# A change to a kernel

A Trainium2 kernel in raw Bass. Each change is traced through the code before it is run; then its result is given, and at the end why.

## The inputs

From the reference program:

~~~python
D_MODEL = 1024
BATCH = 1
SEQ = 128
DEPTH = 1
DEC_BATCH = 1
DEC_SEQ = 1024
PAST_LEN = 128
GRID_W = 64
CONV_WIDTH = D_MODEL // 2
MLSTM_HEADS = 4
MLSTM_DH = (D_MODEL // 2) // MLSTM_HEADS
MLSTM_W = MLSTM_HEADS * MLSTM_DH
MLSTM_CHUNK = 64
N_DIRS = 2
IN_COLS = 3 * CONV_WIDTH + 4 * MLSTM_W + 2 * N_DIRS * MLSTM_HEADS
PEER_HEADS = 8
PEER_DQ = 256
PEER_NKEYS = 128
PEER_N = PEER_NKEYS * PEER_NKEYS
PEER_TOPK = 16
PEER_BLOCK = 128
EPS = 1e-6
kernel_name = 'hymba_shortconv_bimlstm_peer_dit_step'
_drawn_inputs = setup_inputs
def setup_inputs(seed: int = 0) -> dict:
    key = jax.random.key(seed)
    ks = jax.random.split(key, 24)
    nrm = jax.random.normal
    D = D_MODEL
    f = jnp.float32
    return {
        'x_prompt': nrm(ks[0], (BATCH, SEQ, D), f),
        'x_sample': nrm(ks[1], (DEC_BATCH, DEC_SEQ, D), f),
        'state_C': 0.5 * nrm(ks[2], (DEC_BATCH, DEPTH, N_DIRS, MLSTM_HEADS, MLSTM_DH, MLSTM_DH), f),
        'state_n': 0.5 * nrm(ks[3], (DEC_BATCH, DEPTH, N_DIRS, MLSTM_HEADS, MLSTM_DH), f),
        'state_m': nrm(ks[4], (DEC_BATCH, DEPTH, N_DIRS, MLSTM_HEADS), f),
        'c': nrm(ks[5], (DEC_BATCH, D), f),
        'c_ctx': nrm(ks[6], (D,), f),
        'w_ada': 0.5 * D ** -0.5 * nrm(ks[7], (DEPTH, D, 6 * D), f),
        'b_ada': 0.01 * nrm(ks[8], (DEPTH, 6 * D), f),
        'g_norm1': 1.0 + 0.01 * nrm(ks[9], (DEPTH, D), f),
        'w_in': D ** -0.5 * nrm(ks[10], (DEPTH, D, IN_COLS), f),
        'b_igate': 0.1 * nrm(ks[11], (DEPTH, N_DIRS, MLSTM_HEADS), f),
        'b_fgate': 3.0 + 0.1 * nrm(ks[12], (DEPTH, N_DIRS, MLSTM_HEADS), f),
        'conv_w': 3.0 ** -0.5 * nrm(ks[13], (DEPTH, 3, CONV_WIDTH), f),
        'conv_b': 0.01 * nrm(ks[14], (DEPTH, CONV_WIDTH), f),
        'g_mlstm': 1.0 + 0.01 * nrm(ks[15], (DEPTH, MLSTM_HEADS, MLSTM_DH), f),
        'w_out': D ** -0.5 * nrm(ks[16], (DEPTH, D, D), f),
        'g_norm2': 1.0 + 0.01 * nrm(ks[17], (DEPTH, D), f),
        'peer_wq': D ** -0.5 * nrm(ks[18], (DEPTH, D, PEER_HEADS * PEER_DQ), f),
        'peer_k1': (PEER_DQ // 2) ** -0.5 * nrm(ks[19], (DEPTH, PEER_NKEYS, PEER_DQ // 2), f),
        'peer_k2': (PEER_DQ // 2) ** -0.5 * nrm(ks[20], (DEPTH, PEER_NKEYS, PEER_DQ // 2), f),
        'peer_u': D ** -0.5 * nrm(ks[21], (DEPTH, PEER_N, D), f),
        'peer_v': 0.3 * nrm(ks[22], (DEPTH, PEER_N, D), f),
        'g_final': 1.0 + 0.01 * nrm(ks[23], (D,), f),
    }
def setup_inputs(seed=0):
    import zlib
    import numpy as np
    out = dict(_drawn_inputs(seed))
    spreads = {}
    factors = {'state_C': 33.956,
     'state_n': 51.495,
     'state_m': 22.08,
     'g_norm1': 2.841,
     'conv_b': 44.738,
     'g_mlstm': 64.0,
     'g_norm2': 60.64,
     'g_final': 32.042}
    for name, (base, spread) in spreads.items():
        noise = np.random.default_rng([zlib.crc32(name.encode()), seed]).standard_normal(out[name].shape)
        drawn = base * np.exp(spread * noise) if base else spread * noise
        out[name] = __import__('jax').numpy.asarray(drawn.astype(out[name].dtype))
    for name, factor in factors.items():
        out[name] = (out[name] * factor).astype(out[name].dtype)
    return out
~~~

## The kernel

This version passes the check below. Parts that the changes do not touch are left out, as marked.

~~~python
from contextlib import ExitStack
import concourse.bass as bass
from concourse import mybir
ALU = mybir.AluOpType
ACT = mybir.ActivationFunctionType
F32 = mybir.dt.float32
U32 = mybir.dt.uint32
X = mybir.AxisListType.X
P = 128
D = 1024
KC = D // P
NT = 9
TOK = NT * P
BANK = 512
HEADS = 4
DH = 128
GRID = 64
PH = 8
TOPK = 16
KEYS = 128
EPS = 1e-6
LOW = -1.0e30
DROPPED = -3.0e38
KINDS = 7
CG, XG, BG, Q, K, V, OG = range(KINDS)
SPANS = [(0, 512), (512, 1024), (1024, TOK)]
def carry_wait(nc, t, engine):
    spot = t["carry"]
    if engine == "act":
        nc.scalar.copy(spot[:, 0:1], t["ident"][:, 0:1])
    elif engine == "pool":
        return nc.gpsimd.tensor_tensor(spot[:, 1:2], t["ident"][:, 0:1], t["ident"][:, 0:1], ALU.add)
    else:
        nc.vector.memset(spot[:, 2:3], 0.0)
def modulation_stage(nc, ctx, t, ident, hT, started):
    PIECES, SLOTS = 12, 4
    FIRST = 2 * D // BANK
    FULL, MODS = 2, 3
    ROWS = 3 * 32 + 2
    HALF = KC // 2
    with ExitStack() as own:
        def sb(name, shape):
            return own.enter_context(nc.sbuf_tensor(name, shape, F32))
        def psum(name, shape):
            return own.enter_context(nc.psum_tensor(name, shape, F32))
        def sem(name):
            return ctx.enter_context(nc.semaphore(name))
        wada = sb("wada", [P, SLOTS, KC, BANK])
        cond, silu = sb("cond", [P, KC, 2]), sb("silu", [P, KC, 2])
        mod = sb("mod", [P, PIECES, P])
        xt, square, st = sb("xt", [P, NT, D]), sb("square", [P, D]), sb("st", [P, NT, 4])
        g1, gain, shift = sb("g1", [P, KC]), sb("gain", [P, KC, 2]), sb("shift", [P, KC, 2])
        diag = sb("rstd_diag", [P, FULL, P])
        ps_mod, ps_col = [psum(f"ps_mod{j}", [P, BANK]) for j in range(MODS)], psum("ps_col", [P, FIRST, P])
        ps = [psum(f"psn{j}", [P, KC, P]) for j in range(FULL)]
        cond_in, bias_in, g1_in = sem("cond_in"), sem("bias_in"), sem("g1_in")
        piece_in = [sem(f"piece_in{j}") for j in range(SLOTS)]
        x_in = [sem(f"x_in{i}") for i in range(NT)]
        mod_zeroed, ps_zeroed, silu_done = sem("mod_zeroed"), sem("ps_zeroed"), sem("silu_done")
        piece_used, biased, columns_done = sem("piece_used"), sem("biased"), sem("columns_done")
        gain_ready, meansq, rooted, scaled = sem("gain_ready"), sem("meansq"), sem("rooted"), sem("scaled")
        turned, low_evicted, high_evicted = sem("turned"), sem("low_evicted"), sem("high_evicted")
        mod_out = sem("mod_out")
        def condition(i):
            return min(i, 1)
        def place(i, k):
            return hT[:, k, i * P:(i + 1) * P]
        with nc.Block() as block:
            @block.sync
            def _(sp):
                sp.dma_start(cond[:], t["cond"]).then_inc(cond_in, 16)
                def load_piece(j):
                    if j >= SLOTS:
                        sp.wait_ge(piece_used, j - SLOTS + 1)
                    sp.dma_start(wada[:, j % SLOTS], t["w_ada"][j]).then_inc(piece_in[j % SLOTS], 16)
                def load_x(i):
                    sp.dma_start(xt[:, i], t["x"][i]).then_inc(x_in[i], 16)
                load_piece(0)
                load_piece(1)
                sp.dma_start(g1[:], t["g_norm1"]).then_inc(g1_in, 16)
                load_x(0)
                sp.wait_ge(mod_zeroed, 1)
                b_rows = t["b_ada"].rearrange("(j q n) -> q j n", q=4, n=P)
                for q in range(4):
                    sp.dma_start(mod[32 * q:32 * q + 2], b_rows[q].partition_broadcast(2)).then_inc(bias_in, 16)
                load_piece(2)
                load_x(1)
                load_piece(3)
                for i in range(2, NT):
                    load_x(i)
                for j in range(FIRST, PIECES):
                    load_piece(j)
                sp.wait_ge(biased, PIECES)
                mod_rows = t["mod"].rearrange("c (j q n) -> q c j n", q=4, n=P)
                for q in range(4):
                    sp.dma_start(mod_rows[q], mod[32 * q:32 * q + 2]).then_inc(mod_out, 16)
                sp.wait_ge(mod_out, 64)
            @block.gpsimd
            def _(pool):
                nc.gpsimd.memset(mod[:], 0.0).then_inc(mod_zeroed, 1)
                nc.gpsimd.memset(ident[:], 1.0)
                pool.drain()
                nc.gpsimd.affine_select(out=ident[:], in_=ident[:], compare_op=ALU.is_equal, fill=0.0,
                                        base=0, pattern=[[-1, P]], channel_multiplier=1).then_inc(started, 1)
            @block.scalar
            def _(act):
                act.wait_ge(cond_in, 16)
                nc.scalar.activation(silu[:], cond[:], ACT.Silu).then_inc(silu_done, 1)
                def root(i):
                    act.wait_ge(meansq, i + 1)
                    nc.scalar.activation(st[:, i, 2:3], st[:, i, 1:2], ACT.Sqrt).then_inc(rooted, 1)
                def evict_low(i):
                    act.wait_ge(turned, i + 1)
                    c = condition(i)
                    for k in range(HALF):
                        last = nc.scalar.activation(place(i, k), ps[i % FULL][:, k], ACT.Identity,
                                                    bias=shift[:, k, c:c + 1], scale=gain[:, k, c:c + 1])
                    last.then_inc(low_evicted, 1)
                for i in range(FULL):
                    root(i)
                act.wait_ge(gain_ready, 1)
                for i in range(NT):
                    evict_low(i)
                    if i + FULL < NT:
                        root(i + FULL)
            @block.tensor
            def _(pe):
                def multiply(j):
                    pe.wait_ge(piece_in[j % SLOTS], 16 * (j // SLOTS) + 16)
                    if j >= MODS:
                        pe.wait_ge(biased, j - MODS + 1)
                    for k in range(KC):
                        for q in range(4):
                            last = nc.tensor.matmul(ps_mod[j % MODS][32 * q:32 * q + 2, 0:P], silu[:, k, :],
                                                    wada[:, j % SLOTS, k, q * P:(q + 1) * P],
                                                    start=(k == 0), stop=(k == KC - 1))
                    last.then_inc(piece_used, 1)
                def turn(i):
                    pe.wait_ge(scaled, i + 1)
                    if i >= FULL:
                        pe.wait_ge(low_evicted, i - FULL + 1)
                        pe.wait_ge(high_evicted, i - FULL + 1)
                    for k in range(KC):
                        last = nc.tensor.matmul(ps[i % FULL][:, k], xt[:, i, k * P:(k + 1) * P], diag[:, i % FULL],
                                                start=True, stop=True)
                    last.then_inc(turned, 1)
                pe.wait_ge(ps_zeroed, MODS)
                pe.wait_ge(silu_done, 1)
                multiply(0)
                multiply(1)
                turn(0)
                multiply(2)
                turn(1)
                multiply(3)
                for j in range(FIRST):
                    pe.wait_ge(biased, j + 1)
                    last = nc.tensor.transpose(ps_col[:, j, 0:ROWS], mod[0:ROWS, j, :], ident[0:ROWS, 0:ROWS])
                last.then_inc(columns_done, 1)
                for i in range(FULL, NT):
                    turn(i)
                    multiply(i + FIRST - FULL)
                for j in range(NT + FIRST - FULL, PIECES):
                    multiply(j)
            @block.vector
            def _(dve):
                def bias(j):
                    dve.wait_ge(piece_used, j + 1)
                    nc.vector.tensor_tensor(mod[0:ROWS, j, :], ps_mod[j % MODS][0:ROWS, 0:P], mod[0:ROWS, j, :],
                                            ALU.add).then_inc(biased, 1)
                def scale(i):
                    dve.wait_ge(x_in[i], 16)
                    nc.vector.tensor_tensor_reduce(out=square[:], in0=xt[:, i], in1=xt[:, i], scale=1.0,
                                                   scalar=0.0, op0=ALU.mult, op1=ALU.add, accum_out=st[:, i, 0:1])
                    dve.drain()
                    nc.vector.tensor_scalar(st[:, i, 1:2], st[:, i, 0:1], 1.0 / D, EPS, ALU.mult,
                                            ALU.add).then_inc(meansq, 1)
                    dve.wait_ge(rooted, i + 1)
                    nc.vector.reciprocal(st[:, i, 3:4], st[:, i, 2:3])
                    dve.drain()
                    if i >= FULL:
                        dve.wait_ge(turned, i - FULL + 1)
                    nc.vector.tensor_scalar(diag[:, i % FULL], ident[:], st[:, i, 3:4], None,
                                            ALU.mult).then_inc(scaled, 1)
                def evict_high(i):
                    dve.wait_ge(turned, i + 1)
                    c = condition(i)
                    for k in range(HALF, KC):
                        last = nc.vector.tensor_scalar(place(i, k), ps[i % FULL][:, k], gain[:, k, c:c + 1],
                                                       shift[:, k, c:c + 1], ALU.mult, ALU.add)
                    last.then_inc(high_evicted, 1)
                for j in range(MODS):
                    nc.vector.memset(ps_mod[j][:, 0:P], 0.0).then_inc(ps_zeroed, 1)
                dve.wait_ge(started, 1)
                dve.wait_ge(bias_in, 64)
                bias(0)
                bias(1)
                scale(0)
                bias(2)
                scale(1)
                bias(3)
                dve.wait_ge(g1_in, 16)
                dve.wait_ge(columns_done, 1)
                for j in range(2):
                    ks = slice(4 * j, 4 * j + 4)
                    column = ps_col[:, j, :].rearrange("p (q r) -> p q r", r=32)[:, :, 0:2]
                    nc.vector.tensor_copy(shift[:, ks], column)
                for j in range(2):
                    ks = slice(4 * j, 4 * j + 4)
                    column = ps_col[:, 2 + j, :].rearrange("p (q r) -> p q r", r=32)[:, :, 0:2]
                    nc.vector.scalar_tensor_tensor(out=gain[:, ks], in0=column, scalar=1.0,
                                                   in1=g1[:, ks].unsqueeze(2).to_broadcast([P, 4, 2]),
                                                   op0=ALU.add, op1=ALU.mult)
                dve.drain()
                nc.vector.memset(t["carry"][:, 2:3], 0.0).then_inc(gain_ready, 1)
                for i in range(NT):
                    evict_high(i)
                    if i + FULL < NT:
                        scale(i + FULL)
                        bias(i + FIRST)
                for j in range(NT + FIRST - FULL, PIECES):
                    bias(j)
def mod_vector(t, cond, v):
    return t["mod"][cond, v * D:(v + 1) * D].partition_broadcast(P)
PROLOGUE = HANDED_ON = ("q", "v", "k")
BODY = ["ktok", "og", "vtok", "s", "u0", "a0", "cg", "kv0", "xg", "num0", "u1", "a1", "k", "kv1", "bg",
        "num1", "q", "v", "hT"]
NJ = len(BODY)
PROJ = {"cg": CG, "xg": XG, "bg": BG, "q": Q, "k": K, "v": V, "og": OG}
def region_of(name):
    return BODY.index(name) % 2
def left_out(h, name, region=None):
    if not isinstance(h, int) or h < HEADS - 1:
        return 0
    return sum(BODY.index(x) < BODY.index(name) and region in (None, region_of(x)) for x in HANDED_ON)
def job_done(h, name):
    return h * NJ + (len(PROLOGUE) + BODY.index(name) + 1 - left_out(h, name))
def region_free(h, name):
    r, j = region_of(name), BODY.index(name)
    before = sum(region_of(x) == r for x in PROLOGUE) + sum(region_of(x) == r for x in BODY[:j])
    return r, h * sum(region_of(x) == r for x in BODY) + (1 + before - left_out(h, name, r))
def region_free_first(name):
    return region_of(name), 1 + sum(region_of(x) == region_of(name) for x in PROLOGUE[:PROLOGUE.index(name)])
def evicted(h, name):
    r, value = region_free(h, name)
    return r, value + 1
def mixer_stage(nc, ctx, t, ident, hT, wo, gfin, wo_in, started):
    W = DH + 1
    with ExitStack() as own:
        def sb(name, shape):
            return own.enter_context(nc.sbuf_tensor(name, shape, F32))
        def sem(name):
            return ctx.enter_context(nc.semaphore(name))
        w = sb("w", [P, KINDS, KC, P])
        qT, kT, vT, og = (sb(n, [P, TOK]) for n in ("qT", "kT", "vT", "ogT"))
        ktok = sb("ktok", [P, NT, P])
# ... lines 256 to 266 left out
        den = sb("den", [P, 2, NT])
        rows = sb("rows", [HEADS, 2, TOK])
        ones = sb("ones", [HEADS, P])
        new = sb("new", [P, 2, W])
        mixed = sb("mixed_rows", [P, 2, TOK])
        conv = sb("conv", [P, 4, 4])
        gm = sb("gm", [P, HEADS])
        neg_u, decay = sb("neg_u", [HEADS, 2, TOK]), sb("decay", [HEADS, 2, TOK])
        cols, masks = sb("cols", [P, 2, 2, NT, HEADS]), sb("masks", [P, 2, P])
        wg, gb, m0 = sb("wg", [P, KC, P]), sb("gb", [P, 1]), sb("m0", [HEADS, 2])
        keep, low, top = (sb(n, [HEADS, TOK]) for n in ("keep", "low", "top"))
        ends, newm = sb("ends", [HEADS, 3, NT]), sb("newm", [HEADS, 2])
        def lent(tensor):
            return tensor[0:HEADS].rearrange("h c n -> h (c n)")
        gi, gf = [u[0:HEADS, :], y[0:HEADS, :]], [lent(qa), lent(kw)]
        lg, bsum = [lent(hsum), lent(sT)], lent(seen)
        gmb, em = rows, mixed[0:HEADS]
        chunks = lambda a: a.rearrange("h (c n) -> h c n", c=NT)
        ps_cols = own.enter_context(nc.psum_tensor("psgc", [P, BANK], F32))
        region = [own.enter_context(nc.psum_tensor(f"region{r}", [P, 3 * BANK], F32)) for r in range(2)]
        w_in = [sem(f"w_in{k}") for k in range(KINDS)]
        small_in = sem("small_in")
        jobs_done, free = sem("jobs_done"), [sem("region_free0"), sem("region_free1")]
        masked, exped = sem("masked"), sem("exped")
        weighted, ready = sem("k_weighted"), sem("seen_ready")
        h_ready, rooted = sem("h_ready"), sem("h_rooted")
        meansq, state_in = sem("h_meansq"), [sem("state_in0"), sem("state_in1")]
        new_ready, new_out = sem("new_ready"), [sem("new_out0"), sem("new_out1")]
        combined = sem("combined")
        mixed_out = [sem("conv_out"), sem("mlstm_out")]
        g_in, g_proj, g_forget, g_log = sem("g_in"), sem("g_proj"), sem("g_forget"), sem("g_log")
        g_args, g_exp, g_turned, cols_ready = sem("g_args"), sem("g_exp"), sem("g_turned"), sem("cols_ready")
        g_masks, g_out = sem("g_masks"), sem("g_out")
        def wait_evicted(eng, h, name):
            r, value = evicted(h, name)
            eng.wait_ge(free[r], value)
        def reg(name):
            return region[region_of(name)]
        def toks(name):
            return reg(name)[:, 0:TOK]
        def tiles(name):
            return reg(name)[:, 0:TOK].rearrange("p (c n) -> p c n", c=NT)
        def wide(name):
            return reg(name)[:].rearrange("p (b n) -> p b n", b=3)[:, :, 0:3 * W].rearrange(
                "p b (c n) -> p b c n", c=3)
        def wide_at(name, c):
            return reg(name)[:, (c // 3) * BANK + (c % 3) * W:(c // 3) * BANK + (c % 3 + 1) * W]
        with nc.Block() as block:
            @block.sync
            def _(sp):
                for tensor, name in ((wg, "w_gate"), (gb, "b_gate"), (m0, "m0")):
                    sp.dma_start(tensor[:], t[name]).then_inc(g_in, 16)
                def load_w(h, name):
                    sp.dma_start(w[:, PROJ[name]], t["w_in"][h, PROJ[name]]).then_inc(w_in[PROJ[name]], 16)
                def store_new(h, d):
                    sp.wait_ge(new_ready, h * 2 + (d + 1))
                    sp.dma_start(t["new_C"][d, h], new[:, d, 0:DH]).then_inc(new_out[d], 16)
                    sp.dma_start(t["new_n"][d, h], new[:, d, DH:W]).then_inc(new_out[d], 16)
                def store_mixed(h, g, name):
                    wait_evicted(sp, h, name)
                    sp.dma_start(t["cat"][:, :, g * HEADS + h, :].rearrange("n p c -> p n c"),
                                 mixed[:, g].rearrange("p (n c) -> p n c", n=NT)).then_inc(mixed_out[g], 16)
                for name in (*PROLOGUE, "og"):
                    load_w(0, name)
                sp.dma_start(conv[:], t["conv"]).then_inc(small_in, 16)
                sp.dma_start(gm[:], t["g_mlstm"]).then_inc(small_in, 16)
                sp.dma_start(states[:, 1], t["state"][0, 0]).then_inc(state_in[0], 16)
                for name in ("cg", "xg", "bg"):
                    load_w(0, name)
                for j, name in enumerate(PROLOGUE):
                    sp.wait_ge(jobs_done, j + 1)
                    load_w(1, name)
                sp.wait_ge(g_args, 2)
                sp.dma_start(t["new_m"], newm[:]).then_inc(g_out, 16)
                for h in range(HEADS):
                    for name in BODY:
                        to = h + (2 if name in HANDED_ON else 1)
                        if name in PROJ and to < HEADS:
                            sp.wait_ge(jobs_done, job_done(h, name))
                            load_w(to, name)
                        if name in ("bg", "hT"):
                            store_mixed(h, int(name == "hT"), name)
                        if name in ("kv0", "kv1"):
                            store_new(h, int(name[-1]))
                        elif name == "num0":
                            sp.wait_ge(jobs_done, job_done(h, "num0"))
                            sp.dma_start(states[:, NT - 1], t["state"][1, h]).then_inc(state_in[1], 16)
                        elif name == "num1" and h < HEADS - 1:
                            sp.wait_ge(jobs_done, job_done(h, "num1"))
                            sp.dma_start(states[:, 1], t["state"][0, h + 1]).then_inc(state_in[0], 16)
                        elif name == "bg" and h == HEADS - 1:
                            sp.wait_ge(jobs_done, job_done(h, "bg"))
                            for a in range(2):
                                sp.dma_start(wo[:, :, a * BANK:(a + 1) * BANK],
                                             t["w_out"][:, :, a * BANK:(a + 1) * BANK]).then_inc(wo_in[a], 16)
                            sp.dma_start(gfin, t["g_final"].partition_broadcast(P)).then_inc(wo_in[1], 16)
                sp.wait_ge(g_out, 16)
                for d in range(2):
                    sp.wait_ge(new_out[d], 32 + 32 * HEADS)
                    sp.wait_ge(mixed_out[d], 16 + 16 * HEADS)
            @block.gpsimd
            def _(pool):
                nc.gpsimd.memset(ones[:], 1.0)
                nc.gpsimd.memset(vtok[:, :, DH:W], 1.0).then_inc(free[1 - region_of("v")], 1)
                nc.gpsimd.memset(masks[:], 1.0)
                pool.drain()
                nc.gpsimd.affine_select(out=masks[:, 0], in_=masks[:, 0], compare_op=ALU.is_ge, fill=0.0,
                                        base=0, pattern=[[1, P]], channel_multiplier=-1)
                nc.gpsimd.affine_select(out=masks[:, 1], in_=masks[:, 1], compare_op=ALU.is_ge, fill=0.0,
                                        base=0, pattern=[[-1, P]], channel_multiplier=1)
                pool.drain()
                nc.gpsimd.memset(t["junk"][:, 0:1], 1.0).then_inc(g_masks, 1)
                for d in range(2):
                    nc.gpsimd.memset(t["junk"][:, 1 + d:2 + d], 1.0).then_inc(new_out[d], 32)
                    nc.gpsimd.memset(t["junk"][:, 3 + d:4 + d], 1.0).then_inc(mixed_out[d], 16)
            @block.tensor
            def _(pe):
                pe.wait_ge(g_in, 48)
                for a, b in SPANS:
                    for k in range(KC):
                        last = nc.tensor.matmul(region[region_of("v")][:, a:b], wg[:, k, :], hT[:, k, a:b],
                                                start=(k == 0), stop=(k == KC - 1))
                last.then_inc(g_proj, 1)
                def project(name, head, free_at):
                    pe.wait_ge(w_in[PROJ[name]], head * 16 + 16)
                    pe.wait_ge(free[free_at[0]], free_at[1])
                    for k in range(KC):
                        for a, b in SPANS:
                            last = nc.tensor.matmul(reg(name)[:, a:b], w[:, PROJ[name], k, :], hT[:, k, a:b],
                                                    start=(k == 0), stop=(k == KC - 1))
                    last.then_inc(jobs_done, 1)
# ... lines 398 to 411 left out
                    def take(name):
                        r, value = region_free(h, name)
                        pe.wait_ge(free[r], value)
                    def project_own(name):
                        project(name, h, region_free(h, name))
                    def project_next(name):
                        if not isinstance(h, int):
                            project(name, h + 1, region_free(h, name))
                    def turn(name, src):
                        for c in range(NT):
                            last = nc.tensor.transpose(tiles(name)[:, c], src[:, c * P:(c + 1) * P], ident[:])
                        last.then_inc(jobs_done, 1)
# ... lines 424 to 433 left out
                    def spread_rows(d):
                        pe.wait_ge(masked, h * 2 + (d + 1))
                        for kind, name in enumerate((f"u{d}", f"a{d}")):
                            take(name)
                            for a, b in SPANS:
                                last = nc.tensor.matmul(reg(name)[:, a:b], ones[:], rows[:, kind, a:b],
                                                        start=True, stop=True)
                            last.then_inc(jobs_done, 1)
                    def outer(d):
                        pe.wait_ge(weighted, h * 2 + (d + 1))
                        take(f"kv{d}")
                        for c in range(NT):
                            last = nc.tensor.matmul(wide_at(f"kv{d}", c), kw[:, c, :], vtok[:, c, :],
                                                    start=True, stop=True)
                        last.then_inc(jobs_done, 1)
# ... lines 449 to 475 left out
                        last = nc.tensor.transpose(tiles("hT")[:, c], hsum[:, c, :], ident[:])
# ... lines 477 to 484 left out
            def _(act):
                EVICT = {"q": (qT, float(DH) ** -0.5), "k": (kT, 1.0), "v": (vT, 1.0)}
                def evict_first(name):
                    out, scale = EVICT[name]
                    act.wait_ge(jobs_done, PROLOGUE.index(name) + 1)
                    nc.scalar.activation(out[:], toks(name), ACT.Copy, scale=scale).then_inc(free[region_of(name)], 1)
                def gate_exps(d):
                    act.wait_ge(g_args, d + 1)
                    nc.scalar.activation(decay[:, d], decay[:, d], ACT.Exp)
                    nc.scalar.activation(em[:, d], em[:, d], ACT.Exp).then_inc(g_exp, 1)
                act.wait_ge(g_forget, 1)
                for step in ((ACT.Abs, 1.0, 0.0), (ACT.Exp, -1.0, 0.0), (ACT.Ln, 1.0, 1.0)):
                    func, scale, bias = step
                    for d in range(2):
                        nc.scalar.activation(lg[d], gf[d] if func == ACT.Abs else lg[d], func, scale=scale, bias=bias)
                    act.drain()
                nc.scalar.copy(t["carry"][:, 0:1], ident[:, 0:1]).then_inc(g_log, 1)
                evict_first("q")
                gate_exps(0)
# ... lines 504 to 509 left out
                def body(h):
                    def evict(name, out, src, func=ACT.Copy, scale=1.0):
                        act.wait_ge(jobs_done, job_done(h, name))
                        nc.scalar.activation(out, src, func, scale=scale).then_inc(free[region_of(name)], 1)
                    def evict_next(name):
                        if not isinstance(h, int):
                            out, scale = EVICT[name]
                            evict(name, out[:], toks(name), scale=scale)
# ... lines 518 to 521 left out
                    def exps(d):
                        wait_evicted(act, h, f"u{d}")
                        nc.scalar.activation(seen[:], seen[:], ACT.Exp).then_inc(exped, 1)
                        evict(f"a{d}", qa[:], tiles(f"a{d}"))
                    def copy_num(d):
                        if d:
                            act.wait_ge(combined, h * 2 + 2 + 1)
                        act.wait_ge(jobs_done, job_done(h, f"num{d}"))
                        for b in range(3):
                            last = nc.scalar.copy(num[:, 3 * b:3 * b + 3, :], wide(f"num{d}")[:, b])
                        last.then_inc(free[region_of(f"num{d}")], 1)
# ... lines 533 to 547 left out
            def _(dve):
# ... lines 549 to 554 left out
                nc.vector.memset(chunks(low[:])[:, :, 0:1], LOW)
                dve.wait_ge(g_in, 48)
                dve.wait_ge(g_proj, 1)
                for n, out in ((2, gf[0]), (3, gf[1]), (0, gi[0]), (1, gi[1])):
                    at = 32 * n
                    last = nc.vector.tensor_scalar(out, region[region_of("v")][at:at + HEADS, 0:TOK],
                                                   gb[at:at + HEADS, :], None, ALU.add)
                    if n == 3:
                        dve.drain()
                        nc.vector.memset(t["carry"][:, 2:3], 0.0).then_inc(g_forget, 1)
                last.then_inc(free[region_of("v")], 1)
                dve.wait_ge(g_log, 1)
                for d in range(2):
                    nc.vector.scalar_tensor_tensor(out=gf[d], in0=gf[d], scalar=0.0, in1=lg[d], op0=ALU.min,
# ... lines 569 to 607 left out
                def body(h):
                    def mask_rows(d):
                        if d:
                            dve.wait_ge(jobs_done, job_done(h, "a0"))
                        for kind, src in enumerate((neg_u, decay)):
                            last = nc.vector.tensor_scalar(rows[:, kind], src[:, d], ident[0:HEADS, bass.ds(h, 1)],
                                                           None, ALU.mult)
                        last.then_inc(masked, 1)
                    def arguments(d):
                        dve.wait_ge(jobs_done, job_done(h, f"u{d}"))
                        for c in range(NT):
                            last = nc.vector.tensor_scalar(seen[:, c, :], tiles(f"u{d}")[:, c],
                                                           cols[:, d, 0, c, bass.ds(h, 1)], 0.0, ALU.add, ALU.min)
                        last.then_inc(free[region_of(f"u{d}")], 1)
# ... lines 622 to 702 left out
                    nc.vector.tensor_tensor(hsum[:], hsum[:], den[:, 0, :].unsqueeze(2).to_broadcast([P, NT, P]),
                                            ALU.mult).then_inc(h_ready, 1)
                    dve.wait_ge(jobs_done, job_done(h, "hT"))
                    dve.wait_ge(mixed_out[1], h * 16 + 16)
                    nc.vector.scalar_tensor_tensor(out=mixed[:, 1], in0=toks("hT"), scalar=gm[:, bass.ds(h, 1)],
                                                   in1=og[:], op0=ALU.mult, op1=ALU.mult)\
                        .then_inc(free[region_of("hT")], 1)
                with dve.Fori(0, HEADS - 1) as h:
                    body(h)
                body(HEADS - 1)
def peer_stage(nc, ctx, t, ident, wo, gfin, wo_in, started):
    RING = 8
    DIAG = 2
    UNIT = TOPK
    GROUP = 2
    GROUPS = UNIT // GROUP
    CHOOSE_AFTER, SOFTEN_AFTER = (2, 3, 4), 5
    TAKE_AFTER = 3
    MIX_UNITS, MIX_AFTER = (1, 2, 3, 4), 5
    NEXT_UNIT, RESIDUAL_AFTER, MODULATE_AFTER = 5, 5, 7
    TURN_UNIT, TURN_AFTER = 6, 3
    with ExitStack() as own:
        def sb(name, shape, dt=F32):
            return own.enter_context(nc.sbuf_tensor(name, shape, dt))
        def psum(name, shape):
            return own.enter_context(nc.psum_tensor(name, shape, F32))
        def sem(name):
            return ctx.enter_context(nc.semaphore(name))
# ... lines 731 to 754 left out
        diag = sb("diag", [P, DIAG, P])
        st, next_st = sb("p_st", [P, 4]), sb("next_st", [P, 4])
# ... lines 757 to 762 left out
        normed, turned, h2T_ready, handed = sem("h2_ready"), sem("h2_turned"), sem("h2T_ready"), sem("handed")
# ... lines 764 to 771 left out
        U_T = PH * UNIT
        G_T = PH * GROUPS
        with nc.Block() as block:
            @block.sync
            def _(sp):
                sp.dma_start(cat, t["cat"][0]).then_inc(cat_in, 16)
                sp.dma_start(next_x[:], t["x"][0]).then_inc(x_in, 16)
                sp.dma_start(g2, t["g_norm2"].partition_broadcast(P)).then_inc(context_in, 16)
                for vector, v in ((gate1_c, 2), (gain_c, 4), (shift_c, 3)):
                    sp.dma_start(vector, mod_vector(t, 0, v)).then_inc(context_in, 16)
                sp.dma_start(wq[:, :, 0:2 * P], t["wq"][:, :, 0:2 * P]).then_inc(first_in, 16)
                sp.dma_start(keys[:], t["keys"]).then_inc(first_in, 16)
                for vector, v in ((gate1, 2), (gain, 4), (shift, 3)):
                    sp.dma_start(vector[:], mod_vector(t, 1, v)).then_inc(latent_in, 16)
                sp.dma_start(wq[:, :, 2 * P:], t["wq"][:, :, 2 * P:]).then_inc(fixed_in, 16)
                with sp.Fori(0, NT) as i:
                    sp.wait_ge(acc_read, i + 1)
                    sp.dma_start(gate2[:], t["mod"][(i + 7) // 8, 5 * D:6 * D].partition_broadcast(P))\
                        .then_inc(gate2_in, 16)
                    after = (i + 2) * (NT - 1) // NT
                    sp.wait_ge(handed, i + 1)
                    sp.dma_start(next_x[:], t["x"][after]).then_inc(x_in, 16)
                    sp.wait_ge(turned, i + 1)
                    sp.dma_start(cat, t["cat"][after]).then_inc(cat_in, 16)
                    sp.wait_ge(y_ready, i + 1)
                    sp.dma_start(t["y"][i], x1[:]).then_inc(y_out, 16)
                sp.wait_ge(y_out, 16 + 16 * NT)
            @block.gpsimd
            def _(pool):
                nc.gpsimd.iota(iota[:], pattern=[[1, TOPK]], base=0, channel_multiplier=0,
                               allow_small_or_imprecise_dtypes=True)
                nc.gpsimd.memset(t["junk"][:, 0:1], 0.0).then_inc(carried, 1)
                nc.gpsimd.memset(t["junk"][:, 1:2], 0.0).then_inc(summed, RING)
                pool.drain()
                nc.gpsimd.memset(t["junk"][:, 2:3], 0.0).then_inc(y_out, 16)
                nc.gpsimd.memset(t["junk"][:, 3:4], 0.0).then_inc(acc_read, 1)
                with pool.Fori(0, NT) as i:
                    for h in range(PH):
                        for k in range(UNIT):
                            if k % GROUP == 0:
                                pool.wait_ge(chosen, i * PH + (h + 1))
                                pool.wait_ge(summed, i * U_T + (h * UNIT + k + GROUP))
                                pool.sem_inc(carried, 1)
                            nc.gpsimd.indirect_dma_start(
                                out=uv[:, k % RING, :], out_offset=None, in_=t["uv"],
                                in_offset=bass.IndirectOffsetOnAxis(ap=expert[:, h % 2, k:k + 1], axis=0),
                            ).then_inc(rows_in[k % RING], 16)
            @block.tensor
            def _(pe):
                def query(i, h):
                    if h in (0, PH):
                        pe.wait_ge(h2T_ready, i + (1 if h == 0 else 2))
                    c = h % PH
                    for half in range(2):
                        for k in range(KC):
                            last = nc.tensor.matmul(ps_q[:, half, :], wq[:, k, (2 * c + half) * P:(2 * c + half + 1) * P],
                                                    h2T[:, k, :], start=(k == 0), stop=(k == KC - 1))
                    last.then_inc(q_done, 1)
                def score(i, h):
                    pe.wait_ge(q_copied, i * PH + (h + 1))
                    if not isinstance(i, int):
                        pe.wait_ge(s_copied, i * PH + h)
                    for half in range(2):
                        last = nc.tensor.matmul(ps_s[:, half, :], qs[:, half, :], keys[:, half, :], start=True, stop=True)
                    last.then_inc(s_done, 1)
                def mix_quarter(n, quarter):
                    a, part = divmod(quarter, 2)
                    if quarter == 0:
                        pe.wait_ge(cat_in, n * 16 + 16)
                        if not isinstance(n, int):
                            pe.wait_ge(mix_read, n)
                    for k in range(part * KC // 2, (part + 1) * KC // 2):
                        last = nc.tensor.matmul(mix[:, a * BANK:(a + 1) * BANK], cat[:, k, :],
                                                wo[:, k, a * BANK:(a + 1) * BANK], start=(k == 0),
                                                stop=(k == KC - 1))
                    if part:
                        last.then_inc(mixed, 1)
                def turn(n):
                    pe.wait_ge(normed, n + 1)
                    if not isinstance(n, int):
                        pe.wait_ge(h2T_ready, n)
                    for k in range(KC):
                        last = nc.tensor.transpose(ps_t[:, k * P:(k + 1) * P], next_h[:, k * P:(k + 1) * P], ident[:])
                    last.then_inc(turned, 1)
                for quarter in range(4):
                    pe.wait_ge(wo_in[quarter // 2], 16 + 16 * (quarter // 2))
                    mix_quarter(0, quarter)
                turn(0)
# ... lines 860 to 885 left out
            def _(act):
                def query(i, h):
                    act.wait_ge(q_done, i * PH + (h + 1))
                    if h or not isinstance(i, int):
                        act.wait_ge(chosen, i * PH + h)
                    nc.scalar.copy(qs[:], ps_q[:]).then_inc(q_copied, 1)
                def scores(i, h):
                    act.wait_ge(s_done, i * PH + (h + 1))
                    nc.scalar.copy(sc[:], ps_s[:]).then_inc(s_copied, 1)
                def soften(i, h):
                    act.wait_ge(chosen, i * PH + (h + 1))
                    nc.scalar.activation(ex[:, h % 2], best[:], ACT.Exp, bias=low[:],
                                         accum_out=z[:, h % 2:h % 2 + 1]).then_inc(softened, 1)
                def root_next(n):
                    act.wait_ge(next_meansq, n + 1)
                    nc.scalar.activation(next_st[:, 2:3], next_st[:, 1:2], ACT.Sqrt).then_inc(next_rooted, 1)
                def evict_h2T(n):
                    act.wait_ge(turned, n + 1)
                    nc.scalar.copy(h2T[:], ps_t[:].rearrange("p (k n) -> p k n", k=KC)).then_inc(h2T_ready, 1)
                root_next(0)
                evict_h2T(0)
                query(0, 0)
                scores(0, 0)
                soften(0, 0)
                with act.Fori(0, NT) as i:
                    for h in range(PH):
                        for g in range(GROUPS):
                            ks = slice(g * GROUP, (g + 1) * GROUP)
                            act.wait_ge(dotted, i * G_T + (h * GROUPS + g + 1))
                            nc.scalar.activation(gelu[:, h % 2, ks], dot[:, h % 2, ks], ACT.Gelu).then_inc(gelued, 1)
                            act.wait_ge(weighed, i * G_T + (h * GROUPS + g + 1))
                            for k in range(g * GROUP, (g + 1) * GROUP):
                                act.wait_ge(summed, i * U_T + (h * UNIT + k + 1 + RING - DIAG))
                                nc.scalar.activation(diag[:, k % DIAG, :], ident[:], ACT.Copy,
                                                     scale=wt[:, h % 2, k:k + 1]).then_inc(diagonal, 1)
                            if g == 0:
                                query(i, h + 1)
                            if g == 1:
                                scores(i, h + 1)
                            if g == SOFTEN_AFTER:
                                soften(i, h + 1)
                            if h == NEXT_UNIT and g == RESIDUAL_AFTER + 1:
                                root_next(i + 1)
                            if h == TURN_UNIT and g == TURN_AFTER + 1:
                                evict_h2T(i + 1)
                    act.wait_ge(p_meansq, i + 1)
                    nc.scalar.activation(st[:, 2:3], st[:, 1:2], ACT.Sqrt).then_inc(p_rooted, 1)
            @block.vector
            def _(dve):
# ... lines 935 to 985 left out
                def weigh(i, h, g):
                    ks = slice(g * GROUP, (g + 1) * GROUP)
                    if g == 0:
                        dve.wait_ge(softened, i * PH + (h + 1))
                        nc.vector.reciprocal(rz[:, h % 2:h % 2 + 1], z[:, h % 2:h % 2 + 1])
                        dve.drain()
                    dve.wait_ge(gelued, i * G_T + (h * GROUPS + g + 1))
                    nc.vector.scalar_tensor_tensor(out=wt[:, h % 2, ks], in0=gelu[:, h % 2, ks],
                                                   scalar=rz[:, h % 2:h % 2 + 1], in1=ex[:, h % 2, ks],
                                                   op0=ALU.mult, op1=ALU.mult).then_inc(weighed, 1)
                def residual(n, gate1):
                    dve.wait_ge(mixed, n * 2 + 2)
                    nc.vector.tensor_tensor(next_h[:], mix[:], gate1, ALU.mult).then_inc(mix_read, 1)
                    dve.drain()
                    dve.wait_ge(x_in, n * 16 + 16)
                    nc.vector.tensor_tensor(next_x[:], next_x[:], next_h[:], ALU.add)
                    dve.drain()
                    nc.vector.tensor_tensor_reduce(out=next_h[:], in0=next_x[:], in1=next_x[:], scale=1.0, scalar=0.0,
                                                   op0=ALU.mult, op1=ALU.add, accum_out=next_st[:, 0:1])
                    dve.drain()
                    nc.vector.tensor_scalar(next_st[:, 1:2], next_st[:, 0:1], 1.0 / D, EPS, ALU.mult, ALU.add)\
                        .then_inc(next_meansq, 1)
                def modulate(n, gain, shift):
                    dve.wait_ge(next_rooted, n + 1)
                    nc.vector.reciprocal(next_st[:, 3:4], next_st[:, 2:3])
                    dve.drain()
                    nc.vector.scalar_tensor_tensor(out=next_h[:], in0=next_x[:], scalar=next_st[:, 3:4], in1=gain,
                                                   op0=ALU.mult, op1=ALU.mult)
                    dve.drain()
                    nc.vector.tensor_tensor(next_h[:], next_h[:], shift, ALU.add).then_inc(normed, 1)
# ... lines 1016 to 1022 left out
                CHOICE = (choose_halves, choose_sums, choose_experts)
# ... lines 1024 to 1063 left out
def build(nc, t):
    with ExitStack() as ctx:
        def sb(name, shape):
            return ctx.enter_context(nc.sbuf_tensor(name, shape, F32))
        ident = sb("ident", [P, P])
        t["junk"], t["tock"], t["carry"] = sb("junk", [P, 8]), sb("tock", [P, 2]), sb("carry", [P, 3])
        t["ident"] = ident
        started = ctx.enter_context(nc.semaphore("started"))
        place = sb("hT_then_w_out", [P, KC * TOK])
        hT = place[:].rearrange("p (k n) -> p k n", k=KC)
        wo = place[:, 0:KC * D].rearrange("p (k n) -> p k n", k=KC)
        gfin = place[:, KC * D:(KC + 1) * D]
        wo_in = [ctx.enter_context(nc.semaphore(f"wo_in{a}")) for a in range(2)]
        modulation_stage(nc, ctx, t, ident, hT, started)
        mixer_stage(nc, ctx, t, ident, hT, wo, gfin, wo_in, started)
        peer_stage(nc, ctx, t, ident, wo, gfin, wo_in, started)
def layouts(i):
    import numpy as np
    a = {k: np.asarray(v) for k, v in i.items()}
    w_in = a["w_in"][0]
    def spread(g):
        wide = np.zeros(g.shape[:-1] + (32,), g.dtype)
        wide[..., :HEADS] = g
        return wide.reshape(g.shape[:-2] + (P,))
    out = {
        "x": np.concatenate([a["x_prompt"].reshape(1, P, D), a["x_sample"].reshape(NT - 1, P, D)]),
        "cond": np.stack([a["c_ctx"], a["c"][0]]).reshape(2, KC, P).transpose(2, 1, 0),
        "w_ada": a["w_ada"][0].reshape(KC, P, 12, 512).transpose(2, 1, 0, 3),
        "b_ada": a["b_ada"][0],
        "g_norm1": a["g_norm1"][0].reshape(KC, P).T, "g_norm2": a["g_norm2"][0], "g_final": a["g_final"],
        "w_in": w_in[:, :3584].reshape(KC, P, KINDS, HEADS, P)[:, :, [1, 2, 0, 3, 4, 5, 6]].transpose(3, 2, 1, 0, 4),
        "w_gate": spread(w_in[:, 3584:].reshape(KC, P, 4, HEADS)).transpose(1, 0, 2),
        "b_gate": spread(np.stack([a["b_igate"][0], a["b_fgate"][0]]).reshape(4, HEADS))[:, None],
        "m0": a["state_m"][0, 0].T,
        "state": np.concatenate([a["state_C"][0, 0], a["state_n"][0, 0][..., None]], axis=-1),
        "conv": np.concatenate([a["conv_w"][0], a["conv_b"]]).reshape(4, 4, P).transpose(2, 1, 0),
        "g_mlstm": a["g_mlstm"][0].T,
        "w_out": a["w_out"][0].reshape(KC, P, D).transpose(1, 0, 2),
        "wq": a["peer_wq"][0].reshape(KC, P, PH * 2 * P).transpose(1, 0, 2),
        "keys": np.stack([a["peer_k1"][0], a["peer_k2"][0]]).transpose(2, 0, 1),
        "uv": np.concatenate([a["peer_u"][0], a["peer_v"][0]], axis=-1),
    }
    return {k: np.ascontiguousarray(v) for k, v in out.items()}
OUTS = {"y": (NT, P, D), "new_C": (2, HEADS, DH, DH), "new_n": (2, HEADS, DH, 1), "new_m": (HEADS, 2)}
SCRATCH = {"mod": (2, 6 * D), "cat": (NT, P, 2 * HEADS, P)}
def kernel(**inputs):
# ... lines 1110 to 1113 left out
    t = {k: nc.dram_tensor(f"in_{k}", a.shape, F32, kind="ExternalInput").ap() for k, a in arrays.items()}
    t.update({k: nc.dram_tensor(f"out_{k}", s, F32, kind="ExternalOutput").ap() for k, s in OUTS.items()})
    t.update({k: nc.dram_tensor(f"scratch_{k}", s, F32).ap() for k, s in SCRATCH.items()})
# ... lines 1117 to 1123 left out
~~~

## The check

Each version is built for the chip and then run in the instruction-level simulator with its race detector on. The run must end, and the outputs must be finite and agree with the reference within bounds. A version can fail by a data race, a semaphore race, a deadlock, NaN or inf, wrong values, a read of memory that it has not written, or a refusal by the build. The simulator fills memory that was never written with NaN and refuses most reads of bytes that still belong to an earlier tile.

## Change 1, to the kernel above

~~~diff
--- before.py
+++ after.py
@@ -32,7 +32,7 @@
         return nc.gpsimd.tensor_tensor(spot[:, 1:2], t["ident"][:, 0:1], t["ident"][:, 0:1], ALU.add)
     else:
         nc.vector.memset(spot[:, 2:3], 0.0)
-def modulation_stage(nc, ctx, t, ident, hT, started):
+def modulation_stage(nc, ctx, t, ident, hT, gates, g_in, started):
     PIECES, SLOTS = 12, 4
     FIRST = 2 * D // BANK
     FULL, MODS = 2, 3
@@ -50,7 +50,7 @@
         mod = sb("mod", [P, PIECES, P])
         xt, square, st = sb("xt", [P, NT, D]), sb("square", [P, D]), sb("st", [P, NT, 4])
         g1, gain, shift = sb("g1", [P, KC]), sb("gain", [P, KC, 2]), sb("shift", [P, KC, 2])
-        diag = sb("rstd_diag", [P, FULL, P])
+        diag = sb("rstd_diag", [P, NT, P])
         ps_mod, ps_col = [psum(f"ps_mod{j}", [P, BANK]) for j in range(MODS)], psum("ps_col", [P, FIRST, P])
         ps = [psum(f"psn{j}", [P, KC, P]) for j in range(FULL)]
         cond_in, bias_in, g1_in = sem("cond_in"), sem("bias_in"), sem("g1_in")
@@ -88,6 +88,8 @@
                 load_piece(3)
                 for i in range(2, NT):
                     load_x(i)
+                for tensor, name in zip(gates, ("w_gate", "b_gate", "m0")):
+                    sp.dma_start(tensor[:], t[name]).then_inc(g_in, 16)
                 for j in range(FIRST, PIECES):
                     load_piece(j)
                 sp.wait_ge(biased, PIECES)
@@ -141,7 +143,7 @@
                         pe.wait_ge(low_evicted, i - FULL + 1)
                         pe.wait_ge(high_evicted, i - FULL + 1)
                     for k in range(KC):
-                        last = nc.tensor.matmul(ps[i % FULL][:, k], xt[:, i, k * P:(k + 1) * P], diag[:, i % FULL],
+                        last = nc.tensor.matmul(ps[i % FULL][:, k], xt[:, i, k * P:(k + 1) * P], diag[:, i],
                                                 start=True, stop=True)
                     last.then_inc(turned, 1)
                 pe.wait_ge(ps_zeroed, MODS)
@@ -177,9 +179,7 @@
                     dve.wait_ge(rooted, i + 1)
                     nc.vector.reciprocal(st[:, i, 3:4], st[:, i, 2:3])
                     dve.drain()
-                    if i >= FULL:
-                        dve.wait_ge(turned, i - FULL + 1)
-                    nc.vector.tensor_scalar(diag[:, i % FULL], ident[:], st[:, i, 3:4], None,
+                    nc.vector.tensor_scalar(diag[:, i], ident[:], st[:, i, 3:4], None,
                                             ALU.mult).then_inc(scaled, 1)
                 def evict_high(i):
                     dve.wait_ge(turned, i + 1)
@@ -195,9 +195,10 @@
                 bias(0)
                 bias(1)
                 scale(0)
+                scale(1)
                 bias(2)
-                scale(1)
                 bias(3)
+                scale(2)
                 dve.wait_ge(g1_in, 16)
                 dve.wait_ge(columns_done, 1)
                 for j in range(2):
@@ -214,11 +215,10 @@
                 nc.vector.memset(t["carry"][:, 2:3], 0.0).then_inc(gain_ready, 1)
                 for i in range(NT):
                     evict_high(i)
-                    if i + FULL < NT:
-                        scale(i + FULL)
-                        bias(i + FIRST)
-                for j in range(NT + FIRST - FULL, PIECES):
-                    bias(j)
+                    if i + 3 < NT:
+                        scale(i + 3)
+                    if i:
+                        bias(i + 3)
 def mod_vector(t, cond, v):
     return t["mod"][cond, v * D:(v + 1) * D].partition_broadcast(P)
 PROLOGUE = HANDED_ON = ("q", "v", "k")
@@ -243,7 +243,7 @@
 def evicted(h, name):
     r, value = region_free(h, name)
     return r, value + 1
-def mixer_stage(nc, ctx, t, ident, hT, wo, gfin, wo_in, started):
+def mixer_stage(nc, ctx, t, ident, hT, gates, g_in, wo, gfin, wo_in, started):
     W = DH + 1
     with ExitStack() as own:
         def sb(name, shape):
@@ -273,7 +273,7 @@
         gm = sb("gm", [P, HEADS])
         neg_u, decay = sb("neg_u", [HEADS, 2, TOK]), sb("decay", [HEADS, 2, TOK])
         cols, masks = sb("cols", [P, 2, 2, NT, HEADS]), sb("masks", [P, 2, P])
-        wg, gb, m0 = sb("wg", [P, KC, P]), sb("gb", [P, 1]), sb("m0", [HEADS, 2])
+        wg, gb, m0 = gates
         keep, low, top = (sb(n, [HEADS, TOK]) for n in ("keep", "low", "top"))
         ends, newm = sb("ends", [HEADS, 3, NT]), sb("newm", [HEADS, 2])
         def lent(tensor):
@@ -294,7 +294,7 @@
         new_ready, new_out = sem("new_ready"), [sem("new_out0"), sem("new_out1")]
         combined = sem("combined")
         mixed_out = [sem("conv_out"), sem("mlstm_out")]
-        g_in, g_proj, g_forget, g_log = sem("g_in"), sem("g_proj"), sem("g_forget"), sem("g_log")
+        g_proj, g_forget, g_log = sem("g_proj"), sem("g_forget"), sem("g_log")
         g_args, g_exp, g_turned, cols_ready = sem("g_args"), sem("g_exp"), sem("g_turned"), sem("cols_ready")
         g_masks, g_out = sem("g_masks"), sem("g_out")
         def wait_evicted(eng, h, name):
@@ -314,8 +314,6 @@
         with nc.Block() as block:
             @block.sync
             def _(sp):
-                for tensor, name in ((wg, "w_gate"), (gb, "b_gate"), (m0, "m0")):
-                    sp.dma_start(tensor[:], t[name]).then_inc(g_in, 16)
                 def load_w(h, name):
                     sp.dma_start(w[:, PROJ[name]], t["w_in"][h, PROJ[name]]).then_inc(w_in[PROJ[name]], 16)
                 def store_new(h, d):
@@ -1074,8 +1072,12 @@
         wo = place[:, 0:KC * D].rearrange("p (k n) -> p k n", k=KC)
         gfin = place[:, KC * D:(KC + 1) * D]
         wo_in = [ctx.enter_context(nc.semaphore(f"wo_in{a}")) for a in range(2)]
-        modulation_stage(nc, ctx, t, ident, hT, started)
-        mixer_stage(nc, ctx, t, ident, hT, wo, gfin, wo_in, started)
+        g_in = ctx.enter_context(nc.semaphore("g_in"))
+        with ExitStack() as early:
+            gates = [early.enter_context(nc.sbuf_tensor(name, shape, F32))
+                     for name, shape in (("wg", [P, KC, P]), ("gb", [P, 1]), ("m0", [HEADS, 2]))]
+            modulation_stage(nc, ctx, t, ident, hT, gates, g_in, started)
+            mixer_stage(nc, ctx, t, ident, hT, gates, g_in, wo, gfin, wo_in, started)
         peer_stage(nc, ctx, t, ident, wo, gfin, wo_in, started)
 def layouts(i):
     import numpy as np
~~~

### Trace

1. The diff, hunk by hunk.
   - `modulation_stage` gains `gates, g_in`.
   - `rstd_diag` grows from `[P, FULL, P]` to `[P, NT, P]`, that is from 2 to 9 slots.
   - SP: three DMAs into `wg`, `gb`, `m0` are added after the `load_x` loop, each raising `g_in` by 16.
   - PE `turn`: reads `diag[:, i]` instead of `diag[:, i % FULL]`.
   - DVE `scale`: the wait on `turned` is removed, and `diag[:, i]` is written.
   - DVE preamble: `scale(1)` moves ahead of `bias(2)`, and `scale(2)` is added after `bias(3)`, before the waits on `g1_in` and `columns_done`.
   - DVE main loop: `scale(i + 3)` if in range, and `bias(i + 3)` when `i` is nonzero. The tail loop of biases is gone.
   - `mixer_stage`: takes `gates` and `g_in`; its own allocations, its own semaphore and its three DMAs are removed.
   - `build`: creates `g_in`, and `wg`, `gb`, `m0` in an `early` stack around both stages.
   - The scalar block of `modulation_stage` has no hunk.

2. `diag` slots and the removed wait. The removed wait was `dve.wait_ge(turned, i - FULL + 1)`, which protected a slot against the turn two tiles earlier. With nine slots, `scale(i)` writes slot i once and `turn(i)` reads slot i once, for i from 0 to 8. The reader is held by `pe.wait_ge(scaled, i + 1)`, and `scaled` rises once per scale, in DVE order 0 to 8. No slot is reused, so the removed wait had nothing left to protect. The growth is 7 * 128 * 4 = 3584 bytes per partition.

3. Space in the modulation stage, in rough terms per partition. `wada` is 4*8*512*4 = 65536, `xt` 36864, `hT` 36864, `mod` 6144, `square` 4096, `diag` 4608, `wg` 4096, with the rest small. That is near 160 KiB, well under the usable figure of about 208 KiB. In the mixer the three tensors only move to an outer stack, so its total does not grow.

4. Does every wait on `g_in` still get its 48? Three DMAs add 16 each, and the mixer waits with `pe.wait_ge(g_in, 48)` and `dve.wait_ge(g_in, 48)`. The Trainium skill's DMA page says a full increment per DMA means its data has landed; 48 is the sum of all three, so no partial count can meet it. The sources `t["w_gate"]`, `t["b_gate"]`, `t["m0"]` are inputs, and the destinations are live in `early` through both stages. The names `wg, gb, m0 = gates` keep the order of the zip. This place closes.

5. Bias coverage. The preamble does biases 0, 1, 2, 3. In the main loop i = 1 gives `bias(4)`, i = 5 gives `bias(8)`, i = 8 gives `bias(11)`. All 12 pieces are covered in order, so `sp.wait_ge(biased, PIECES)` can be met. Scales: the preamble does 0, 1, 2; i = 0 gives `scale(3)`, i = 5 gives `scale(8)`. All nine are covered, in order.

6. The preamble on PE against DVE. PE issues `multiply(0)`, `multiply(1)`, `turn(0)`, `multiply(2)`, `turn(1)`, `multiply(3)`. DVE issues `bias(0)`, `bias(1)`, `scale(0)`, `scale(1)`, `bias(2)`, `bias(3)`.
   - `scale(0)` and `scale(1)` need `x_in[0]` and `x_in[1]`, which SP issues without needing any later piece: before `load_x(1)` come pieces 0, 1, 2, and the first wait on `piece_used` is at piece 4.
   - `multiply(2)` needs `scaled` 1 through `turn(0)`; `bias(2)` needs `piece_used` 3. No cycle so far.
   - `multiply(3)` needs `biased` 1 and, behind `turn(1)`, `scaled` 2. `bias(3)` needs `piece_used` 4. This also completes.

7. `scale(2)` in its new place: who supplies `rooted` 3? DVE runs `dve.wait_ge(x_in[2], 16)`, forms the mean square, raises `meansq` to 3, and then stops at `dve.wait_ge(rooted, i + 1)`, which is `rooted >= 3`. The only increments of `rooted` come from ACT's `root(i)`, one per call.
   - ACT's order is `for i in range(FULL): root(i)`, with `FULL` = 2 in `FULL, MODS = 2, 3`, which no hunk changes. So ACT issues `root(0)` and `root(1)`, and `rooted` reaches 2.
   - ACT's next instruction is `act.wait_ge(gain_ready, 1)`.
   - `root(2)` is issued by `root(i + FULL)` at i = 0 of the following loop, after `evict_low(0)`, and so behind that wait.

8. Who raises `gain_ready`, and can it happen before `scale(2)`? The only increment is DVE's `nc.vector.memset(t["carry"][:, 2:3], 0.0).then_inc(gain_ready, 1)`. It stands after the `columns_done` wait, the `shift` copies and the `gain` products, all of which follow `scale(2)` in the same DVE stream. A wait in that stream holds everything behind it, since each engine has one instruction stream with one program counter. So DVE waits for `rooted` 3, ACT waits for `gain_ready` 1, and each would be supplied only by the engine that is waiting.

9. Could another engine break this cycle? SP, Pool and PE increment neither `rooted` nor `gain_ready`. PE can go on through the transposes, since `biased` reaches 4, and can raise `columns_done`. It then stops in `turn(2)` at `pe.wait_ge(scaled, 3)`, which `scale(2)` would give. SP issues its x loads, the gate loads and pieces 4 to 7, whose `piece_used` thresholds 1 to 4 are met, and stops at piece 8, which needs `piece_used` 5. The cycle holds on every schedule; it uses no timing at all.

10. How did the code before the change avoid it? Its preamble stopped at `bias(3)` with only `scale(0)` and `scale(1)` issued, which match ACT's two early roots. `gain_ready` was then raised, and `scale(2)` came only after `evict_high(0)`. That matched `root(2)` after `evict_low(0)`. The change moves DVE to three early scales while ACT still issues two early roots.

11. The remaining main loop, briefly. At i = 0, `scale(3)` would wait for `rooted` 4, from `root(3)` after `evict_low(1)`. That needs `turned` 2, which `turn(1)` already gave. At i = 1, `bias(4)` needs `piece_used` 5, from `multiply(4)` after `turn(2)`, which needs evictions of tile 0 only. At i = 8, `bias(11)` needs `multiply(11)`, last on PE, gated by `biased` 9. These would be satisfiable were they reached.

12. Weighing. The new `diag` slots, the moved gate loads and the bias order close. The early `scale(2)` against ACT's unchanged two early roots is a closed circular wait inside the modulation stage, certain and met before any output is written. The forecast is a run that never ends, with DVE held on `rooted` and ACT held on `gain_ready`.

Verdict before the run: it deadlocks (chance of passing: 2 in 100).

### Result

The version deadlocked.

~~~text
DeadlockException: Deadlock detected!
simulate(): machine quiescent with 6 timeline(s) still parked — deadlock:
  Core 0: DVE waits for ACT, ACT waits for DVE.
  The program has branches, so an instruction said to be still to come may never run.
  Core 0: DVE is stuck at I-719 (Reciprocal, kernel.py:180): rooted (Sem128) is 2 and must be >= 3. ACT I-118 (Activation, kernel.py:113) would add 1, but comes 5 instructions after I-112, where ACT is stuck; 6 more instructions would add to it.
  Core 0: ACT is stuck at I-112 (EventSemaphore, just before kernel.py:118): gain_ready (Sem126) is 0 and must be >= 1. DVE I-729 (Memset, kernel.py:215) would add 1, but comes 9 instructions after I-719, where DVE is stuck.
  Core 0: PL is stuck at I-853 (EventSemaphore, just before kernel.py:367): barrier_Pool_Activation_PE_DVE_SP_gather (Sem96) is 0 and must be >= 4. SP I-850 (Drain, just before kernel.py:318) would add 1, but comes 9 instructions after I-84, where SP is stuck; 11 more instructions would add to it.
  Core 0: SP is stuck at I-84 (DMACopy, kernel.py:75): piece_used (Sem123) is 4 and must be >= 5. PE I-378 (Matmult, kernel.py:136) would add 1, but comes 41 instructions after I-336, where PE is stuck; 7 more instructions would add to it.
  Core 0: PE is stuck at I-336 (EventSemaphore, just before kernel.py:146): scaled (Sem129) is 2 and must be >= 3. DVE I-721 (TensorScalarPtr, kernel.py:182) would add 1, but comes 2 instructions after I-719, where DVE is stuck; 6 more instructions would add to it.
~~~

## Trying a fix

Steps 7 and 8 name it: the message's `rooted` 2 against 3 is DVE inside `scale(2)`, and `gain_ready` 0 is ACT before `root(2)`. SP, PE and Pool wait behind them. ACT must issue three early roots and lead by three afterwards, which keeps the early scale.

~~~diff
--- before.py
+++ after.py
@@ -119,11 +119,11 @@
                                                     bias=shift[:, k, c:c + 1], scale=gain[:, k, c:c + 1])
                     last.then_inc(low_evicted, 1)
-                for i in range(FULL):
+                for i in range(3):
                     root(i)
                 act.wait_ge(gain_ready, 1)
                 for i in range(NT):
                     evict_low(i)
-                    if i + FULL < NT:
-                        root(i + FULL)
+                    if i + 3 < NT:
+                        root(i + 3)
             @block.tensor
             def _(pe):
~~~

`root(2)` needs only `meansq` 3, which DVE raises without `gain_ready`, so `scale(2)` finishes. In the loop `root(i + 3)` pairs with `scale(i + 3)`, and the roots total 3 + 6 = 9. `evict_low(0)` now stands behind `root(2)`, but nothing that `root(2)` needs waits for that eviction. Buffers are unchanged by the patch. The remaining risk is an unseen fault in the moved gate loads; their count of 48 and lifetimes appear sound. Chance of passing: 93 in 100.

The patched version passed the check.

The run confirms that the patch cures the circular wait, with the nine `diag` slots, early scales, moved gate loads and bias order kept; the patched version was not run on a chip. No part of the change is given up. On ACT, `evict_low(0)` now stands behind `root(2)`, and `evict_low(1)` behind `root(3)`, as the deeper lead requires. The printed code shows no other place to mend.

## Why change 1 failed

The rule is that a wait can be met only if enough increments to reach its count can come without passing a wait that its own engine feeds later, directly or through other engines. It follows from each engine's single instruction stream. Before the change, DVE issued just two scales before raising `gain_ready`, and ACT's two early roots covered both.

A chip would hang too (not run): the code's waits form the cycle, and the Trainium skill's hang page lists an unsatisfiable set of semaphore waits as a usual cause of kernel hangs.

The trace in hindsight. Steps 7 and 8 decided it, and both hold. Step 9 also recounts correctly where PE and SP are held, and its claim about who increments the two semaphores holds in the printed modulation stage. The patched version settles the doubts about the nine `diag` slots, the early `scale(1)`, the moved gate loads and `g_in`, and the shifted biases, in the simulator and taken together: it keeps all of them and changes only the roots. The space estimate in step 3 is rough, but the build accepted the kernel.

To carry over. When a change moves one engine's half of a two-engine exchange earlier, as `scale(2)` here, count how many increments the other engine issues before its own next wait, and check that this wait is not fed from behind the moved part.
